# A change to a kernel

A Trainium2 kernel in raw Bass for eight cores. Each change is traced through the code before it is run; then its result is given, and at the end why.

## The inputs

From the reference program:

~~~python
D_MODEL = 1024
BATCH = 32
SEQ = 256
DEPTH = 2
DEC_BATCH = 4
DEC_SEQ = 2048
PAST_LEN = 256
GRID_W = 64
POOL_WIDTH = D_MODEL // 4
POOL_GROUPS = 4
POOL_GROUP_DIM = POOL_WIDTH // POOL_GROUPS
POOL_WINDOWS = (2, 4, 8, 16)
HY_WIDTH = D_MODEL // 4
HY_ORDER = 2
HY_DIRS = 2
HY_BANDS = 16
HY_EMB = 1 + 2 * HY_BANDS
HY_FFN = 64
HY_SHORT = 3
HY_TARGET = 1e-2
HY_FAST = 0.3
HY_SLOW = 1.5
NA_HEAD_DIM = 64
NA_WIDTH = D_MODEL // 2
NA_HEADS = NA_WIDTH // NA_HEAD_DIM
NA_MAX_KH = 8
NA_KW = 16
MIX_WIDTH = POOL_WIDTH + HY_WIDTH + NA_WIDTH
IN_WIDTH = POOL_WIDTH + (HY_ORDER + 1) * HY_WIDTH + 3 * NA_WIDTH
D_FF = 4 * D_MODEL
N_MOD = 6
NORM_EPS = 1e-6
Q_BLOCK = 128
def setup_inputs(seed: int = 0) -> dict:
    key = jax.random.key(seed)
    ks = jax.random.split(key, 32)
    f32 = jnp.float32
    D = D_MODEL
    def nrm(k, shape, scale):
        return scale * jax.random.normal(k, shape, f32)
    return {
        "x_prompt": nrm(ks[0], (BATCH, SEQ, D), 1.0),
        "x_sample": nrm(ks[1], (DEC_BATCH, DEC_SEQ, D), 1.0),
        "cache_k": nrm(ks[2], (DEC_BATCH, DEPTH, PAST_LEN, NA_HEADS, NA_HEAD_DIM), 1.0),
        "cache_v": nrm(ks[3], (DEC_BATCH, DEPTH, PAST_LEN, NA_HEADS, NA_HEAD_DIM), 1.0),
        "c": nrm(ks[4], (DEC_BATCH, D), 1.0),
        "c_ctx": nrm(ks[5], (D,), 1.0),
        "norm1_g": 1.0 + nrm(ks[6], (DEPTH, D), 0.02),
        "norm2_g": 1.0 + nrm(ks[7], (DEPTH, D), 0.02),
        "w_mod": nrm(ks[8], (DEPTH, D, N_MOD * D), 0.5 * D ** -0.5),
        "b_mod": nrm(ks[9], (DEPTH, N_MOD * D), 0.01),
        "w_in": nrm(ks[10], (DEPTH, D, IN_WIDTH), D ** -0.5),
        "pool_w": nrm(ks[11], (DEPTH, POOL_GROUPS, POOL_GROUP_DIM, POOL_GROUP_DIM), POOL_GROUP_DIM ** -0.5),
        "pool_scale": 1.0 + nrm(ks[12], (DEPTH, POOL_WIDTH), 0.1),
        "hy_conv_w": nrm(ks[13], (DEPTH, HY_SHORT, (HY_ORDER + 1) * HY_WIDTH), HY_SHORT ** -0.5),
        "hy_conv_b": nrm(ks[14], (DEPTH, (HY_ORDER + 1) * HY_WIDTH), 0.01),
        "hy_f1_w": nrm(ks[15], (DEPTH, HY_EMB, HY_FFN), 2.0 * HY_EMB ** -0.5),
        "hy_f1_b": nrm(ks[16], (DEPTH, HY_FFN), 0.1),
        "hy_f1_freq": 1.0 + nrm(ks[17], (DEPTH, HY_FFN), 0.1),
        "hy_f2_w": nrm(ks[18], (DEPTH, HY_FFN, HY_FFN), 2.0 * HY_FFN ** -0.5),
        "hy_f2_b": nrm(ks[19], (DEPTH, HY_FFN), 0.1),
        "hy_f2_freq": 1.0 + nrm(ks[20], (DEPTH, HY_FFN), 0.1),
        "hy_f3_w": nrm(ks[21], (DEPTH, HY_FFN, HY_DIRS * HY_ORDER * HY_WIDTH), HY_FFN ** -0.5),
        "hy_bias": nrm(ks[22], (DEPTH, HY_ORDER, HY_WIDTH), 0.1),
        "q_norm_g": 1.0 + nrm(ks[23], (DEPTH, NA_HEAD_DIM), 0.02),
        "k_norm_g": 1.0 + nrm(ks[24], (DEPTH, NA_HEAD_DIM), 0.02),
        "rel_bias": nrm(ks[25], (DEPTH, NA_HEADS, 2 * NA_MAX_KH - 1, 2 * NA_KW - 1), 0.1),
        "w_out": nrm(ks[26], (DEPTH, MIX_WIDTH, D), MIX_WIDTH ** -0.5),
        "w_up": nrm(ks[27], (DEPTH, D, D_FF), D ** -0.5),
        "w_down": nrm(ks[28], (DEPTH, D_FF, D), D_FF ** -0.5),
    }
~~~

## The kernel

This version passes the check below. Parts that the changes do not touch are left out, as marked.

~~~python
import numpy as np
import ml_dtypes
import concourse.bass as bass
import concourse.mybir as mybir
from concourse.bass_utils import run_bass_kernel_spmd
F32 = mybir.dt.float32
BF16 = mybir.dt.bfloat16
ALU = mybir.AluOpType
AF = mybir.ActivationFunctionType
AX = mybir.AxisListType
NPBF = ml_dtypes.bfloat16
D = 1024
NT = 2048
# ... lines 14 to 23 left out
PL = 94
# ... lines 25 to 30 left out
class Arena:
# ... lines 32 to 34 left out
        self.persist = self.BASE
# ... lines 36 to 53 left out
    def s(self, name, shape, dt):
        t = self._alloc(name, shape, dt, self.cur)
        self.cur += self._bytes(shape, dt)
        assert self.cur <= self.TOP, f"SBUF overflow at {name}: {self.cur}"
        return t
    def reset(self, to=None):
        self.cur = self.persist if to is None else to
    def at(self, name, shape, dt, off):
        return self._alloc(name, shape, dt, off)
    def mark(self):
        return self.cur
# ... lines 65 to 79 left out
        self.base = 0
    def at(self, n):
        return self.base + n
def build_nc():
    nc = bass.Bass("TRN2", target_bir_lowering=False)
    def din(name, shape, dt=F32):
        return nc.dram_tensor(name, list(shape), dt, kind="ExternalInput").ap()
# ... lines 87 to 95 left out
    f3_w = din("f3_w", [2, 64, 1024])
    small = din("small", [128, NV])
    sfilt_d = din("sfilt", [128, 4])
    gqk = din("gqk", [2, 128, 1024])
    gcol = din("gcol", [2, 128, 2])
    cachek = din("cachek", [2, 256, 512])
# ... lines 102 to 106 left out
    bias_d = din("biasbank", [2, 8, 128, 60 * 64], BF16)
# ... lines 108 to 116 left out
    v_out = nc.dram_tensor("vout", [2, NT, 512], F32, kind="ExternalOutput").ap()
    khat = nc.dram_tensor("khat", [2, 2, 8, 128, 1024], F32, kind="Internal").ap()
    pe, act, dve, pool, sp = nc.tensor, nc.scalar, nc.vector, nc.gpsimd, nc.sync
    A = Arena(nc)
# ... lines 121 to 125 left out
    BANKS = [psG[:, 0:512], psG[:, 512:1024], psO[:, :], psS0[:, 0:512], psS0[:, 512:1024],
# ... lines 127 to 145 left out
    def sig(name):
        if name not in sigs:
            sigs[name] = Sig(nc, name)
        return sigs[name]
    def closes(**counts):
        for name, n in counts.items():
            sigs[name].base += n
# ... lines 153 to 166 left out
    sp.dma_start(out=smallt[:, :], in_=small).then_inc(const_ld.h, 16)
    sp.dma_start(out=sfilt[:, :], in_=sfilt_d).then_inc(const_ld.h, 16)
    sp.dma_start(out=identb[:, :], in_=identb_d).then_inc(const_ld.h, 16)
    sp.dma_start(out=identf[:, :], in_=identf_d).then_inc(const_ld.h, 16)
    sp.dma_start(out=onesm[:, :], in_=onesm_d).then_inc(const_ld.h, 16)
# ... lines 172 to 177 left out
    wn_ld = sig("wn_ld")
    def pool_prefetch(kind, l, hh=0, parts=(0, 1, 2)):
        if kind == "pool":
            pool.dma_start(out=WN[:, :, 0:256], in_=wsrc(w_in[l], 0, D, 0, 256)).then_inc(wn_ld.h, 16)
            return 1
        if kind == "attn":
            for part in parts:
                c0 = 1024 + part * 512 + hh * 256
                pool.dma_start(out=WN[:, :, part * 256:(part + 1) * 256],
                               in_=wsrc(w_in[l], 0, D, c0, c0 + 256)).then_inc(wn_ld.h, 16)
            return len(parts)
        pool.dma_start(out=WN[:, :, :], in_=wsrc(w_in[l], 0, D, 256, 1024)).then_inc(wn_ld.h, 16)
        return 1
    ada_mm = sig("ada_mm")
    pm = BANKS[6]
    def pe_ada(wmt, j0, ncols, silu_c):
# ... lines 194 to 197 left out
        m.then_inc(ada_mm.h, 1)
    NADA = 6
    def prologue():
# ... lines 201 to 214 left out
        rstd, tmpn = norm_scratch(A.mark())
        wm = [A.s(f"wm{i}", [128, 8, 512], BF16) for i in range(2)]
        rnf_off = A.mark()
# ... lines 218 to 221 left out
        kst = [A.s(f"kst{i}", [128, 2, 512], F32) for i in range(2)]
# ... lines 223 to 229 stand in the diff
        fb = A.s("fb", [128, 2], F32)
        SB = [BANKS[0], BANKS[1]]
        EB, OB = BANKS[0], BANKS[1]
        KB = [BANKS[4], BANKS[5]]
# ... lines 234 to 237 left out
        flt_ld, w3_ld, wnt_ld, dec_ld = sig("flt_ld"), sig("w3_ld"), sig("wnt_ld"), sig("dec_ld")
# ... lines 239 to 245 stand in the diff
            sig("fb_done"), sig("kd_mm"), sig("kd_ev"), sig("abs_done"), sig("kn_mm"))
        rnf_done, rn_done, u_done, ad_done, ad_sub = (
            sig("rnf_done"), sig("rn_done"), sig("u_done"), sig("ad_done"), sig("ad_sub"))
# ... lines 249 to 257 stand in the diff
                sp.dma_start(out=w1[:, l * 64:(l + 1) * 64], in_=f1_w[l]).then_inc(flt_ld.h, 16)
            sp.wait_ge(w2_zero.h, w2_zero.at(1))
# ... lines 260 to 294 left out
        def pool_prog():
            def slab(sl):
                if sl >= 2:
                    pool.wait_ge(ada_mm.h, ada_mm.at(sl - 1))
                pool.dma_start(out=wm[sl % 2][:, :, :],
# ... lines 300 to 306 stand in the diff
                slab(sl)
# ... lines 308 to 320 left out
            return n_wn
        def pe_prog():
            def ada(sl):
                if sl == 0:
                    pe.wait_ge(silu_done.h, silu_done.at(1))
                pe.wait_ge(wm_ld[sl % 2].h, wm_ld[sl % 2].at(16 * (sl // 2 + 1)))
                pe_ada(wm[sl % 2], sl * 4, 4, silu_c)
            def taps(l, t):
# ... lines 329 to 340 stand in the diff
                    pe.wait_ge(wnt_ld.h, wnt_ld.at(16))
# ... lines 342 to 344 left out
                for cb in range(2):
                    m = pe.matmul(NB[cb], lhsT=wn[:, t, :], rhs=absk[g % 2][:, cb * 512:(cb + 1) * 512],
# ... lines 347 to 417 left out
        def act_prog():
# ... lines 419 to 434 left out
            def filters(n):
# ... lines 436 to 438 left out
                act.copy(out=ke[:, :], in_=EB).then_inc(ke_ev.h, 1)
                act.wait_ge(ko_mm.h, ko_mm.at(n + 1))
                act.copy(out=ko[:, :], in_=OB).then_inc(ko_ev.h, 1)
# ... lines 442 to 444 left out
            for n in range(16):
# ... lines 446 to 449 left out
                elif n == 8:
                    scale(1)
            for n in range(16, 32):
                filters(n)
                if n in (18, 20, 22, 24):
# ... lines 455 to 457 left out
                    act_squares(b, range(0, 8, 2))
# ... lines 459 to 461 left out
                if n in (24, 26, 28, 30):
                    for k in range(8):
# ... lines 464 to 469 stand in the diff
            for li in range(2):
# ... lines 471 to 554 left out
        n_wn = pool_prog()
# ... lines 556 to 558 left out
        closes(wm_ld0=16 * NADA // 2, wm_ld1=16 * NADA // 2, x_tr=32, x_ev0=16, x_ev1=16, flt_ld=80, w3_ld=32, wnt_ld=16, dec_ld=16, ada_mm=NADA, wn_ld=16 * n_wn)
        norm_closes(4)
        stage_barrier()
    def ada_rest(l, j0, j1):
        dve.tensor_tensor(out=modv[:, l, j0:j1], in0=pm[:, j0:j1], in1=sm(l * PL + C_BMOD + j0, j1 - j0),
                          op=ALU.add).then_inc(mod_sum.h, 1)
        mod_sum.base += 1
    def ada_scale(l, which):
        cg, cs = ((C_N1G, 8), (C_N2G, 32))[which]
        dve.wait_ge(mod_sum.h, mod_sum.base)
# ... lines 569 to 574 left out
    def norm_scratch(where=None):
        o = A.mark() if where is None else where
        rstd = [A.at(f"rstd{i}", [128, 512], F32, o + 2048 * i) for i in range(2)]
        tmpn = [A.at(f"tmpn{i}", [128, 512], F32, o + 4096 + 2048 * i) for i in range(2)]
# ... lines 579 to 587 stand in the diff
        bs = slice(b * 512, (b + 1) * 512)
        for k in ks:
# ... lines 590 to 619 left out
        closes(sqa_done=4, sqd_done=n_sqd, ssq_mm=4, ln_done=4, rstd_done=4, xs_done=32, hn_done=32)
    wo_ld, wo_mm, x_upd = sig("wo_ld"), sig("wo_mm"), sig("x_upd")
    def wout_load(l, wo, rows):
        for n, row0 in enumerate(rows):
            pool.dma_start(out=wo[:, 2 * n:2 * n + 2, :],
                           in_=wsrc(w_out[l], row0, row0 + 256, 0, D)).then_inc(wo_ld.h, 16)
        wo_ld.base += 16 * len(rows)
    def pe_wout(ys, wo):
        pe.wait_ge(wo_ld.h, wo_ld.base)
        for n in range(32):
            dc, b = n // 4, n % 4
            if n >= 4:
                pe.wait_ge(x_upd.h, x_upd.at(n - 3))
            for kc in range(4):
                m = pe.matmul(BANKS[n % 4], lhsT=wo[:, kc, dc * 128:(dc + 1) * 128],
                              rhs=ys[kc // 2][:, kc % 2, b * 512:(b + 1) * 512], start=(kc == 0), stop=(kc == 3))
            m.then_inc(wo_mm.h, 1)
    def dve_wout(l, gate_col):
        for n in range(32):
            dc, b = n // 4, n % 4
            bs = slice(b * 512, (b + 1) * 512)
            dve.wait_ge(wo_mm.h, wo_mm.at(n + 1))
# ... lines 642 to 647 stand in the diff
        ypT = A.s("ypT", [128, 2, NT], BF16)
        apool = A.s("apool", [128, 4, 3, 4, 128], BF16)
        wblk = A.s("wblk", [128, 2, 128], BF16)
        upool = A.s("upool", [128, 16, 256], BF16)
        pooledT = A.s("pooledT", [128, 2, NT], BF16)
        apool_ld, wblk_zero, wblk_ld = sig("apool_ld"), sig("wblk_zero"), sig("wblk_ld")
        up_mm, up_ev0, up_ev1 = sig("pup_mm"), sig("pup_ev0"), sig("pup_ev1")
        band_mm, band_ev0, band_ev1 = sig("band_mm"), sig("band_ev0"), sig("band_ev1")
        yp_mm, yp_ev = sig("yp_mm"), sig("yp_ev")
# ... lines 657 to 668 stand in the diff
            pe.wait_ge(wn_ld.h, wn_ld.base)
# ... lines 670 to 704 left out
        def act_prog():
            for i in range(0, 16, 2):
                act.wait_ge(up_mm.h, up_mm.at(i + 1))
                act.copy(out=upool[:, i, :], in_=BANKS[0][:, 0:256]).then_inc(up_ev0.h, 1)
# ... lines 709 to 713 left out
            for n in range(8):
                b, gp = n // 2, n % 2
                act.wait_ge(yp_mm.h, yp_mm.at(n + 1))
                act.activation(out=ypT[:, gp, b * 512:(b + 1) * 512], in_=BANKS[n % 4], func=AF.Identity,
                               scale=sm(lo + C_PSC + gp)).then_inc(yp_ev.h, 1)
# ... lines 719 to 729 left out
        n_wn = pool_prog()
        pe_prog()
        act_prog()
        dve_prog()
        closes(apool_ld=16, wblk_zero=1, wblk_ld=64, pup_mm=16, pup_ev0=8, pup_ev1=8, band_mm=16, band_ev0=8,
               band_ev1=8, yp_mm=8, yp_ev=8, wn_ld=16 * n_wn)
        stage_barrier()
        return ypT
    def attn_phase(l, hh, ypT):
        A.reset()
        kept = A.s("kept", [128, 2, NT], BF16)
# ... lines 741 to 763 stand in the diff
        QKB = [BANKS[3], BANKS[4], BANKS[5]]
        VB = [BANKS[0], BANKS[1]]
        QTB, KTB = psT[:, 0:256], psO[:, :].bitcast(BF16)[:, 0:256]
        def bc64(t, first, n, width):
            a_ = t[:, :]
            return bass.AP(tensor=a_.tensor, offset=a_.offset + first, ap=[[width, 128], [1, n], [0, 64]])
        ebt_ld = [sig(f"ebt_ld{i}") for i in range(4)]
        gk_ld, gt_ld, kc_ld, vc_ld = sig("gk_ld"), sig("gt_ld"), sig("kc_ld"), sig("vc_ld")
        kc_tr, kct_done, qk_mm, v_mm = sig("kc_tr"), sig("kct_done"), sig("qk_mm"), sig("v_mm")
        gprod_done, v_ev, va_done, ss_done, rs_done = (
            sig("gprod_done"), sig("v_ev"), sig("va_done"), sig("ss_done"), sig("rs_done"))
# ... lines 775 to 802 stand in the diff
            def half(q):
                c0 = 3072 + (hh * 6 + q) * 256
                if q >= 2:
                    pool.wait_ge(ada_mm.h, ada_mm.at(q - 1))
                pool.dma_start(out=wmh[q % 2][:, :, :],
                               in_=wsrc(w_mod[l], 0, D, c0, c0 + 256)).then_inc(wm_ld[q % 2].h, 16)
            for q in range(min(2, NHALF)):
                half(q)
            pool.wait_ge(gk_ld.h, gk_ld.at(16))
            for i in range(16):
                p2 = i % 2
                if i in (5, 7, 9, 11) and NHALF:
# ... lines 815 to 829 stand in the diff
                                         in_=kc_tok[:, t, c * 128:(c + 1) * 128], identity=identb[:, :])
                m.then_inc(kc_tr.h, 1)
            pe.wait_ge(wn_ld.h, wn_ld.base)
            def mm(i):
                ts_ = slice(i * 128, (i + 1) * 128)
                if i >= 3:
                    pe.wait_ge(knr_done.h, knr_done.at(i - 2))
                for k in range(8):
                    m = pe.matmul(QKB[i % 3], lhsT=hT[:, k, ts_], rhs=WN[:, k, 0:512], start=(k == 0),
                                  stop=(k == 7))
                m.then_inc(qk_mm.h, 1)
                if i >= 2:
                    pe.wait_ge(v_ev.h, v_ev.at(i - 1))
                for k in range(8):
                    m = pe.matmul(VB[i % 2][:, 0:256], lhsT=hT[:, k, ts_], rhs=WN[:, k, 512:768],
                                  start=(k == 0), stop=(k == 7))
# ... lines 846 to 854 stand in the diff
                                     identity=identb[:, :])
                m.then_inc(q_tr.h, 1)
                if i >= 1:
                    pe.wait_ge(kt_done.h, kt_done.at(i))
                for c in range(2):
                    m = pe.transpose(out=KTB[:, c * 128:(c + 1) * 128],
                                     in_=qkb[i % 3][:, 256 + c * 128:256 + (c + 1) * 128], identity=identb[:, :])
# ... lines 862 to 873 stand in the diff
                    pe_ada(wmh[q % 2], 24 + (hh * 6 + q) * 2, 2, silu_c)
            tr(15)
        def act_qkv():
            def cached():
                act.wait_ge(kc_tr.h, kc_tr.at(1))
                act.wait_ge(gt_ld.h, gt_ld.at(16))
                for t in range(2):
                    act.activation(out=KcT[:, :, t * 128:(t + 1) * 128],
                                   in_=psT[:, t * 256:(t + 1) * 256].rearrange("p (c k) -> p c k", c=2),
                                   func=AF.Identity, scale=gtmp[:, 0:1]).then_inc(kct_done.h, 1)
            def kt(i):
# ... lines 885 to 887 left out
                act.activation(out=KT[:, :, i * 128:(i + 1) * 128],
                               in_=KTB.rearrange("p (c t) -> p c t", c=2), func=AF.Identity,
                               scale=gprod[:, 0:1]).then_inc(kt_done.h, 1)
            for i in range(16):
                p2 = i % 2
                act.wait_ge(qk_mm.h, qk_mm.at(i + 1))
                if i >= 2:
# ... lines 895 to 908 stand in the diff
                act.activation(out=rs[p2][:, :], in_=ss[p2][:, :], func=AF.Ln, scale=1.0 / 64.0,
                               bias=eps_ap).then_inc(ln_ss.h, 1)
                act.wait_ge(ln_ss.h, ln_ss.at(i + 1))
                act.activation(out=rs[p2][:, :], in_=rs[p2][:, :], func=AF.Exp,
                               scale=-0.5).then_inc(rs_done.h, 1)
                hl, part = i // 4, i % 4
                if part == 0:
                    act.wait_ge(ebt_ld[hl].h, ebt_ld[hl].at(16))
                act.activation(out=ebt[hl][:, part * 960:(part + 1) * 960],
                               in_=ebt[hl][:, part * 960:(part + 1) * 960], func=AF.Exp).then_inc(eb_exp.h, 1)
            kt(14)
            kt(15)
        def dve_qkv():
            dve.memset(Vaug[:, :, :, 64:65], 1.0)
            dve.wait_ge(gt_ld.h, gt_ld.at(16))
            dve.tensor_tensor(out=gprod[:, :], in0=gtmp[:, 0:1], in1=gtmp[:, 1:2],
                              op=ALU.mult).then_inc(gprod_done.h, 1)
            def qt(i):
                dve.wait_ge(q_tr.h, q_tr.at(i + 1))
                dve.tensor_copy(out=QT[:, :, i * 128:(i + 1) * 128],
                                in_=QTB.rearrange("p (c t) -> p c t", c=2)).then_inc(qt_done.h, 1)
            for i in range(16):
                p2 = i % 2
# ... lines 932 to 941 left out
                dve.tensor_tensor(out=qkb[i % 3][:, :].rearrange("p (h c) -> p h c", h=8),
                                  in0=QKB[i % 3].rearrange("p (h c) -> p h c", h=8),
                                  in1=bc64(rs[p2], 0, 8, 8), op=ALU.mult).then_inc(qkb_done.h, 1)
                if i >= 2:
                    dve.wait_ge(kn_done.h, kn_done.at(i - 1))
                dve.tensor_tensor(out=knr[p2][:, :].rearrange("p (h c) -> p h c", h=4),
                                  in0=QKB[i % 3][:, 256:512].rearrange("p (h c) -> p h c", h=4),
                                  in1=bc64(rs[p2], 4, 4, 8), op=ALU.mult).then_inc(knr_done.h, 1)
            qt(14)
            qt(15)
            if NHALF:
                dve.wait_ge(ada_mm.h, ada_mm.at(NHALF))
                ada_rest(l, 24 + hh * 12, 36 + hh * 12)
                if hh == 1:
# ... lines 956 to 961 left out
        pe.wait_ge(vc_ld.h, vc_ld.at(16))
# ... lines 963 to 985 stand in the diff
        step_of = {kind_n: s for s, kind_n in enumerate(STEPS)}
        last_key = [keys_of(i)[-1] for i in range(16)]
        last_use = [key_rows(j)[1] // 2 - 1 for j in range(16)]
        def head(hl):
            return hl // 2, slice((hl % 2) * 64, (hl % 2 + 1) * 64)
        def values_at(s):
            if not LAG <= s < 80 + LAG:
# ... lines 993 to 1015 stand in the diff
                pe.wait_ge(bm_done.h, bm_done.at(hl * 16 + last_key[i] + 1))
                if i % 4 == 0:
                    pe.wait_ge(sc_exp.h, sc_exp.at(hl * 20 + step_of["ctx", i // 4] + 1))
                    if u >= 2:
                        pe.wait_ge(yt_done.h, yt_done.at(u - 1))
                out = psOs[u % 2][:, (i % 4) * 65:(i % 4 + 1) * 65]
                for n, j in enumerate(keys_of(i)):
                    c0 = PAD + 128 * i - 64 * key_rows(j)[0]
                    pe.matmul(out, lhsT=PT[(hl * 16 + j) % NPT][:, c0:c0 + 128], rhs=Vaug[:, j, hl, :],
                              start=(n == 0), stop=False)
                for t in range(2):
                    m = pe.matmul(out, lhsT=PTc[u % 3][:, t, (i % 4) * 128:(i % 4 + 1) * 128], rhs=Vc[:, t, hl, :],
                                  start=False, stop=(t == 1))
                m.then_inc(pv_mm.h, 1)
# ... lines 1030 to 1036 left out
        def act_core():
            for s in range(80):
                hl, (kind, j) = s // 20, STEPS[s % 20]
                act.wait_ge(sc_mm.h, sc_mm.at(s + 1))
# ... lines 1041 to 1046 left out
                else:
                    g = hl * 16 + j
                    n = (key_rows(j)[1] - key_rows(j)[0]) * 64
                    if g >= NPT:
                        g_ = g - NPT
                        act.wait_ge(pv_mm.h, pv_mm.at(g_ // 16 * 16 + last_use[g_ % 16] + 1))
                    act.activation(out=PT[g % NPT][:, PAD:PAD + n], in_=psS[s % 3][:, 0:n], func=AF.Exp,
                                   scale=0.125).then_inc(sc_exp.h, 1)
        def dve_core():
            for t in PT:
                dve.memset(t[:, 0:PAD], 0.0)
            def out(u):
                o = psOs[u % 2][:, 0:260].rearrange("p (i c) -> p i c", c=65)
                hl, i0 = u // 4, u % 4 * 4
                dve.wait_ge(pv_mm.h, pv_mm.at(u * 4 + 4))
                dve.reciprocal(out=rcp[u % 2][:, :].rearrange("p (i c) -> p i c", c=1),
                               in_=o[:, :, 64:65]).then_inc(rcp_done.h, 1)
                dve.wait_ge(rcp_done.h, rcp_done.at(u + 1))
                dve.tensor_tensor(out=ytok[:, i0:i0 + 4, hl * 64:(hl + 1) * 64], in0=o[:, :, 0:64],
                                  in1=bc64(rcp[u % 2], 0, 4, 4), op=ALU.mult).then_inc(yt_done.h, 1)
            for s in range(80 + LAG):
                if s < 80:
                    hl, (kind, j) = s // 20, STEPS[s % 20]
                    if kind == "key":
                        n = (key_rows(j)[1] - key_rows(j)[0]) * 64
                        p = PT[(hl * 16 + j) % NPT][:, PAD:PAD + n]
                        dve.wait_ge(sc_exp.h, sc_exp.at(s + 1))
                        dve.tensor_tensor(out=p, in0=p, in1=ebt[hl][:, bias_col(j):bias_col(j) + n],
                                          op=ALU.mult).then_inc(bm_done.h, 1)
# ... lines 1076 to 1085 stand in the diff
        y_tr, y_ev0, y_ev1 = sig("y_tr"), sig("y_ev0"), sig("y_ev1")
        YB = [psT[:, 0:512], psO[:, :].bitcast(BF16)[:, 0:512], BANKS[5].bitcast(BF16)[:, 0:512],
              BANKS[6].bitcast(BF16)[:, 0:512]]
        def y_place(g):
            return ynaT[:, :, g * 256:(g + 1) * 256].rearrange("p c (i t) -> p c i t", i=2)
        def y_bank(g):
            return YB[g % 4].rearrange("p (c i t) -> p c i t", c=2, i=2)
        def pe_out():
# ... lines 1094 to 1102 left out
            if hh == 0:
# ... lines 1104 to 1106 left out
        def act_out():
            for g in range(0, 8, 2):
                act.wait_ge(y_tr.h, y_tr.at(g + 1))
                act.copy(out=y_place(g), in_=y_bank(g)).then_inc(y_ev0.h, 1)
# ... lines 1111 to 1119 left out
        closes(y_tr=8, y_ev0=4, y_ev1=4)
# ... lines 1121 to 1124 left out
    def hyena_phase(l, ynaT):
        A.reset()
        A.s("kept", [128, 2, NT], BF16)
        lo = l * PL
# ... lines 1129 to 1134 left out
        sp.dma_start(out=tab[:, 0, :, :], in_=tab_d[0].rearrange("p (a m) -> p a m", a=8)).then_inc(tab_ld.h, 16)
        sp.dma_start(out=tab[:, 1, :, :], in_=tab_d[1].rearrange("p (a m) -> p a m", a=8)).then_inc(tab_ld.h, 16)
        mark = A.mark()
# ... lines 1138 to 1185 left out
        closes(hu_mm=24, hu_ev=48, cv_step=18, cv_done=6)
        stage_barrier()
        A.reset(mark)
        WN_OFF = HT_OFF + 32768
        wo = A.at("wo", [128, 4, D], BF16, WN_OFF)
# ... lines 1191 to 1220 left out
        def every_other(t, cc, t0_, n=512):
            a_ = t[:, cc, t0_:t0_ + 1]
# ... lines 1223 to 1330 left out
        def dve_fft():
# ... lines 1332 to 1338 left out
            for o in range(2):
# ... lines 1340 to 1344 left out
                for j in range(8):
# ... lines 1346 to 1359 left out
                    def twice(r):
                        a_ = k[:, :, r, :]
# ... lines 1362 to 1417 left out
        closes(z_tr=16, z_ev0=8, z_ev1=8, f_mm=16, od_ev=16, xpm_done=16, u_done=16, uv_done=16, y_done=16, pm_done=32,
               ie_mm=16, io_mm=32, gst_done=16, ze_new=8, zo_new=8)
# ... lines 1420 to 1427 left out
    def mlp_phase(l, ys, wo):
# ... lines 1429 to 1437 left out
        up_mm, relu_done, sq_done, dn_mm, xm_upd = (
# ... lines 1439 to 1451 left out
        def pool_prog():
            def load(n):
                fg, kind, hf = loads[n]
# ... lines 1455 to 1475 left out
            n_wn = 0
# ... lines 1477 to 1482 left out
            for fg in range(4):
# ... lines 1484 to 1500 left out
                if fg == 0 and l + 1 < 2:
                    n_wn = pool_prefetch("pool", l + 1) + pool_prefetch("attn", l + 1, 0, (1, 2))
            return n_wn
        def pe_prog():
# ... lines 1505 to 1531 left out
            for fg in range(4):
# ... lines 1533 to 1554 left out
                for n in range(32):
# ... lines 1556 to 1558 left out
                    if dc >= 4 and wts[1] is None:
                        wts[1] = tile(fg, "dn", 1)
                    if n >= 4:
                        pe.wait_ge(xm_upd.h, xm_upd.at(fg * 32 + n - 3))
# ... lines 1563 to 1571 left out
                        ssq(b - 1, 1)
            if l == 0:
# ... lines 1574 to 1581 stand in the diff
                    act.wait_ge(sq_done.h, sq_done.at(g - 1))
                act.activation(out=rl[g % 2][:, :], in_=BANKS[g % 4], func=AF.Relu).then_inc(relu_done.h, 1)
# ... lines 1584 to 1603 left out
                act_shift(l, 1, 3, g - 8, tmpn)
            for g in range(16, 128):
# ... lines 1606 to 1613 stand in the diff
                        act_shift(l + 1, 0, b - 1, k, tmpn)
            act_rstd(3, QB[1], rstd)
            for k in range(8):
                act_shift(l + 1, 0, 3, k, tmpn)
        def dve_prog():
            for n in range(32):
# ... lines 1620 to 1622 left out
                dve.scalar_tensor_tensor(out=xT[:, dc, bs], in0=BANKS[n % 4], scalar=modv[:, l, 16 + dc:17 + dc],
                                         in1=xT[:, dc, bs], op0=ALU.mult, op1=ALU.add).then_inc(x_upd.h, 1)
# ... lines 1625 to 1628 left out
        def dve_down():
            for fg in range(4):
                for n in range(32):
                    dc, b = place(fg, "dn", n)
                    if l == 0 and fg == 1 and n == 12:
                        dve.wait_ge(ada_mm.h, ada_mm.at(6))
# ... lines 1635 to 1649 left out
        n_wn = pool_prog()
# ... lines 1651 to 1658 left out
        closes(up_mm=128, relu_done=128, act_done=128, dn_mm=128, xm_upd=128, wn_ld=16 * n_wn, ada_mm=NSLAB,
               wo_mm=32, x_upd=32)
# ... lines 1661 to 1665 left out
    def store_y():
# ... lines 1667 to 1681 left out
        def act_prog():
            for i in range(NTILE):
# ... lines 1684 to 1686 left out
                act.copy(out=yst[i % 2][:, 0:512], in_=BANKS[0]).then_inc(yo_ev0.h, 1)
# ... lines 1688 to 1702 left out
        dve_prog()
        sp_prog()
    prologue()
    for l in range(2):
        ypT = pool_phase(l)
        attn_phase(l, 0, ypT)
        ynaT = attn_phase(l, 1, None)
        ys, wo = hyena_phase(l, ynaT)
        mlp_phase(l, ys, wo)
    store_y()
    return nc
# ... lines 1714 to 1746 left out
def _pool_consts(L, nblk):
# ... lines 1748 to 1750 left out
    for g, wd in enumerate((2, 4, 8, 16)):
        lo = np.clip(tl - wd // 2, 0, L - 1)
# ... lines 1753 to 1766 left out
def _bias_bank(rel_bias, sample):
    out = np.full((2, 8, 128, 60 * 64), np.nan, np.float32)
    for j in range(16):
        lo, hi = key_rows(j)
# ... lines 1771 to 1783 left out
        c0 = bias_col(j)
# ... lines 1785 to 1804 left out
def make_in_maps(inp):
# ... lines 1806 to 1814 left out
    gqk = np.zeros((2, 128, 1024), np.float32)
    for l in range(2):
        gqk[l, :, 0:512] = np.tile(g["q_norm_g"][l], 8)[None, :]
        gqk[l, :, 512:1024] = np.tile(g["k_norm_g"][l], 8)[None, :]
    shared["gqk"] = gqk
    gcol = np.zeros((2, 128, 2), np.float32)
    for l in range(2):
        gcol[l, :, 0] = np.tile(g["q_norm_g"][l], 2)
        gcol[l, :, 1] = np.tile(g["k_norm_g"][l], 2)
# ... lines 1824 to 1827 left out
    for core in range(8):
# ... lines 1829 to 1832 left out
        for l in range(2):
            lo = l * PL
# ... lines 1835 to 1884 left out
~~~

## The check

Each version is built for the chip and then run in the instruction-level simulator with its race detector on. The run must end, and the outputs must be finite and agree with the reference within bounds. A version can fail by a data race, a semaphore race, a deadlock, NaN or inf, wrong values, a read of memory that it has not written, or a refusal by the build. The simulator fills memory that was never written with NaN and refuses most reads of bytes that still belong to an earlier tile. The race detector takes semaphore waits and drains, with what follows from them, as order. Queue order serves between TensorE's matmuls and transposes, except in the row-tile case below; on another engine it does not order a compute instruction's write after an earlier compute instruction's read, whatever the distance. It also counts as data races, when nothing orders them, two engines on one PSUM bank and 32-partition quadrant, reads included; two matmuls from different row tiles of one tiling mode into one bank and quadrant; and two Pool instructions in which different Q7 cores both read or both write the same 16 partitions, the cores being counted from each operand's start partition. A wait on an engine's compute instruction covers its earlier compute instructions. Most reads of SBUF or PSUM bytes last written under another tensor's name are refused, padding included.

## Change 1, to the kernel above

~~~diff
--- before.py
+++ after.py
@@ -223,7 +223,7 @@
         h2_off = A.mark()
         h2 = A.s("h2", [128, NT], BF16)
         xst = [A.at("xst0", [128, D], F32, rnf_off), A.at("xst1", [128, D], F32, h2_off)]
-        w3 = A.s("w3", [128, 1024], BF16)
+        w3 = [A.s(f"w3{i}", [128, 1024], BF16) for i in range(2)]
         w1 = A.s("w1", [33, 128], F32)
         w2 = A.s("w2", [128, 128], F32)
         sigm = A.s("sigm", [128, 8], F32)
@@ -239,7 +239,7 @@
         fw_ld = [sig(f"fw_ld{i}") for i in range(NR)]
         kh_st = [sig("kh_st0"), sig("kh_st1")]
         x_ld = [sig(f"x_ld{i}") for i in range(2)]
-        sg_done, silu_done, w2_zero = sig("sg_done"), sig("silu_done"), sig("w2_zero")
+        sg_done, silu_done, w2_zero, w3_zero = sig("sg_done"), sig("silu_done"), sig("w2_zero"), sig("w3_zero")
         sine_mm, sine_pre, sine_dve, sine_red, h_done = (
             sig("sine_mm"), sig("sine_pre"), sig("sine_dve"), sig("sine_red"), sig("h_done"))
         fb_done, kd_mm, kd_ev, abs_done, kn_mm = (
@@ -249,9 +249,9 @@
         ke_mm, ko_mm, ke_ev, ko_ev, kst_done, mod_done = (
             sig("ke_mm"), sig("ko_mm"), sig("ke_ev"), sig("ko_ev"), sig("kst_done"), sig("mod_done"))
         x_tr, x_ev0, x_ev1 = sig("x_tr"), sig("x_ev0"), sig("x_ev1")
-        def tokens(l, tile):
-            a_ = h2[l * 64:(l + 1) * 64, 256 * (tile % 8) + tile // 8:256 * (tile % 8) + tile // 8 + 1]
-            return bass.AP(tensor=a_.tensor, offset=a_.offset, ap=[[a_.ap[0][0], 64], [2, 128]])
+        def tokens(tile):
+            a_ = h2[:, 256 * (tile % 8) + tile // 8:256 * (tile % 8) + tile // 8 + 1]
+            return bass.AP(tensor=a_.tensor, offset=a_.offset, ap=[[a_.ap[0][0], 128], [2, 128]])
         def sp_prog():
             sp.dma_start(out=zT[:, :], in_=zT_d).then_inc(flt_ld.h, 16)
             for l in range(2):
@@ -300,7 +300,7 @@
                                in_=wsrc(w_mod[0], 0, D, sl * 512, (sl + 1) * 512)).then_inc(wm_ld[sl % 2].h, 16)
             slab(0)
             for l in range(2):
-                pool.dma_start(out=w3[l * 64:(l + 1) * 64, :], in_=f3_w[l]).then_inc(w3_ld.h, 16)
+                pool.dma_start(out=w3[l][l * 64:(l + 1) * 64, :], in_=f3_w[l]).then_inc(w3_ld.h, 16)
             slab(1)
             n_wn = pool_prefetch("pool", 0) + pool_prefetch("attn", 0, 0, (1, 2))
             for sl in range(2, NADA):
@@ -329,12 +329,12 @@
                 g = l * 16 + t
                 if g == 0:
                     pe.wait_ge(w3_ld.h, w3_ld.at(32))
+                    pe.wait_ge(w3_zero.h, w3_zero.at(2))
                     pe.wait_ge(h_done.h, h_done.at(2))
                 for cb in range(2):
                     if g >= 1:
                         pe.wait_ge(kd_ev.h, kd_ev.at(2 * g - 1 + cb))
-                    pe.matmul(KB[cb], lhsT=tokens(l, t), rhs=w3[l * 64:(l + 1) * 64, cb * 512:(cb + 1) * 512],
-                              start=True, stop=True).then_inc(kd_mm.h, 1)
+                    pe.matmul(KB[cb], lhsT=tokens(t), rhs=w3[l][:, cb * 512:(cb + 1) * 512], start=True, stop=True).then_inc(kd_mm.h, 1)
             def norm(l, t):
                 g = l * 16 + t
                 if g == 0:
@@ -464,6 +464,8 @@
                         act_shift(0, 0, (n - 24) // 2, k, tmpn)
         def dve_prog():
             dve.memset(w2[:, :], 0.0).then_inc(w2_zero.h, 1)
+            for l in range(2):
+                dve.memset(w3[l][(1 - l) * 64:(2 - l) * 64, :], 0.0).then_inc(w3_zero.h, 1)
             dve.wait_ge(sg_done.h, sg_done.at(1))
             dve.tensor_tensor(out=silu_c[:, :], in0=sigm[:, :], in1=sm(C_COND, 8),
                               op=ALU.mult).then_inc(silu_done.h, 1)
@@ -579,9 +581,11 @@
         if where is None:
             A.reset(o + 8192)
         return rstd, tmpn
-    def act_squares(b, ks):
+    def act_squares(b, ks, ready=None):
         bs = slice(b * 512, (b + 1) * 512)
         for k in ks:
+            if ready is not None:
+                act.wait_ge(ready[0], ready[1] + k)
             i = act.activation(out=hT[:, k, bs], in_=xT[:, k, bs], func=AF.Square)
         i.then_inc(sqa_done.h, 1)
     def dve_squares(b, ks):
@@ -642,6 +646,23 @@
             dve.scalar_tensor_tensor(out=xT[:, dc, bs], in0=BANKS[n % 4],
                                      scalar=modv[:, l, gate_col + dc:gate_col + dc + 1], in1=xT[:, dc, bs],
                                      op0=ALU.mult, op1=ALU.add).then_inc(x_upd.h, 1)
+    EBT_OFF = A.persist + 43200
+    def attn_tables():
+        ebt = [A.at(f"ebt{i}", [128, 60 * 64], BF16, EBT_OFF + 7680 * i) for i in range(4)]
+        o = EBT_OFF + 4 * 7680
+        return (ebt, A.at("kc_tok", [128, 2, 256], BF16, o), A.at("gkrow", [128, 256], F32, o + 1024),
+                A.at("gtmp", [128, 2], F32, o + 2048))
+    def sp_attn_tables(l, hh):
+        ebt, _, gkrow, gtmp = attn_tables()
+        sp.dma_start(out=gkrow[:, :], in_=gqk[l, :, 512:768]).then_inc(sig("gk_ld").h, 16)
+        sp.dma_start(out=gtmp[:, :], in_=gcol[l]).then_inc(sig("gt_ld").h, 16)
+        for hl in range(4):
+            sp.dma_start(out=ebt[hl][:, :], in_=bias_d[l, hh * 4 + hl]).then_inc(sig(f"ebt_ld{hl}").h, 16)
+    def pool_attn_tables(l, hh):
+        kc_tok = attn_tables()[1]
+        pool.dma_start(out=kc_tok[:, :, :],
+                       in_=cachek[l].rearrange("(t p) c -> p t c", p=128)[:, :, hh * 256:(hh + 1) * 256]
+                       ).then_inc(sig("kc_ld").h, 16)
     def pool_phase(l):
         A.reset()
         lo = l * PL
@@ -657,12 +678,15 @@
         def sp_prog():
             sp.dma_start(out=apool[:, :, :, :, :],
                          in_=apool_d.rearrange("p (a r g t) -> p a r g t", a=4, r=3, g=4)).then_inc(apool_ld.h, 16)
+            assert A.mark() <= EBT_OFF
+            sp_attn_tables(l, 0)
         def pool_prog():
             pool.wait_ge(wblk_zero.h, wblk_zero.at(1))
             for g in range(4):
                 gp, gl = g // 2, g % 2
                 pool.dma_start(out=wblk[gl * 64:(gl + 1) * 64, gp, gl * 64:(gl + 1) * 64],
                                in_=pool_w[l, g]).then_inc(wblk_ld.h, 16)
+            pool_attn_tables(l, 0)
             pool.wait_ge(up_mm.h, up_mm.at(16))
             return pool_prefetch("attn", l, 0, (0,))
         def pe_prog():
@@ -741,23 +765,21 @@
         QT = A.s("QT", [128, 2, NT], BF16)
         KT = A.s("KT", [128, 2, NT], BF16)
         Vaug = A.s("Vaug", [128, 16, 4, 65], BF16)
-        kc_tok = A.s("kc_tok", [128, 2, 256], BF16)
         KcT = A.s("KcT", [128, 2, 256], BF16)
         Vc = A.s("Vc", [128, 2, 4, 65], BF16)
         ytok = A.s("ytok", [128, 16, 256], BF16)
         gprod = A.s("gprod", [128, 1], F32)
-        gkrow = A.s("gkrow", [128, 256], F32)
-        ebt_off = A.mark()
-        ebt = [A.s(f"ebt{i}", [128, 60 * 64], BF16) for i in range(4)]
-        markB = A.mark()
-        gtmp = A.s("gtmp", [128, 2], F32)
+        ebt, kc_tok, gkrow, gtmp = attn_tables()
+        ebt_off, markB = EBT_OFF, EBT_OFF + 4 * 7680
+        assert A.mark() <= EBT_OFF
+        A.reset(markB + 2080)
         sq = [A.s(f"sq{i}", [128, 512], F32) for i in range(2)]
         ss = [A.s(f"ss{i}", [128, 8], F32) for i in range(2)]
         rs = [A.s(f"rs{i}", [128, 8], F32) for i in range(2)]
         knr = [A.s(f"knr{i}", [128, 256], F32) for i in range(2)]
-        kn = [A.s(f"kn{i}", [128, 256], F32) for i in range(2)]
+        kn = [A.s(f"kn{i}", [128, 256], F32) for i in range(3)]
         qkb = [A.s(f"qkb{i}", [128, 512], BF16) for i in range(3)]
-        vf = [A.s(f"vf{i}", [128, 256], F32) for i in range(2)]
+        vf = [A.s(f"vf{i}", [128, 256], F32) for i in range(3)]
         wmh = [A.s(f"wmh{i}", [128, 8, 256], BF16) for i in range(2)] if l == 0 else []
         wm_ld = [sig(f"wm_ld{i}") for i in range(2)]
         NHALF = 6 if l == 0 else 0
@@ -775,28 +797,25 @@
         sq_done, qkb_done, knr_done, kn_done, q_tr, k_tr, qt_done, kt_done = (
             sig("sq_done"), sig("qkb_done"), sig("knr_done"), sig("kn_done"), sig("q_tr"), sig("k_tr"),
             sig("qt_done"), sig("kt_done"))
-        v_st = [sig("v_st0"), sig("v_st1")]
-        k_st = [sig("k_st0"), sig("k_st1")]
+        v_st = [sig(f"v_st{i}") for i in range(3)]
+        k_st = [sig(f"k_st{i}") for i in range(3)]
         ln_ss, eb_exp = sig("ln_ss"), sig("eb_exp")
         def sp_qkv():
-            sp.dma_start(out=gkrow[:, :], in_=gqk[l, :, 512:768]).then_inc(gk_ld.h, 16)
-            sp.dma_start(out=gtmp[:, :], in_=gcol[l]).then_inc(gt_ld.h, 16)
-            for hl in range(4):
-                sp.dma_start(out=ebt[hl][:, :], in_=bias_d[l, hh * 4 + hl]).then_inc(ebt_ld[hl].h, 16)
+            if hh == 1:
+                sp_attn_tables(l, hh)
             for i in range(16):
                 ts_ = slice(i * 128, (i + 1) * 128)
                 sp.wait_ge(v_ev.h, v_ev.at(i + 1))
-                sp.dma_start(out=v_out[l, ts_, hh * 256:(hh + 1) * 256], in_=vf[i % 2][:, :]).then_inc(v_st[i % 2].h, 16)
+                sp.dma_start(out=v_out[l, ts_, hh * 256:(hh + 1) * 256], in_=vf[i % 3][:, :]).then_inc(v_st[i % 3].h, 16)
                 sp.wait_ge(kn_done.h, kn_done.at(i + 1))
                 sp.dma_start(out=k_out[l, ts_, hh * 256:(hh + 1) * 256],
-                             in_=kn[i % 2][:, :]).then_inc(k_st[i % 2].h, 16)
-            for i in range(2):
-                sp.wait_ge(v_st[i].h, v_st[i].at(128))
-                sp.wait_ge(k_st[i].h, k_st[i].at(128))
+                             in_=kn[i % 3][:, :]).then_inc(k_st[i % 3].h, 16)
+            for i in range(3):
+                sp.wait_ge(v_st[i].h, v_st[i].at(16 * len(range(i, 16, 3))))
+                sp.wait_ge(k_st[i].h, k_st[i].at(16 * len(range(i, 16, 3))))
         def pool_qkv():
-            pool.dma_start(out=kc_tok[:, :, :],
-                           in_=cachek[l].rearrange("(t p) c -> p t c", p=128)[:, :, hh * 256:(hh + 1) * 256]
-                           ).then_inc(kc_ld.h, 16)
+            if hh == 1:
+                pool_attn_tables(l, hh)
             pool.dma_start(out=Vc[:, :, :, :],
                            in_=cachev[l].rearrange("(t p) (h c) -> p t h c", p=128, c=65)[:, :, hh * 4:(hh + 1) * 4, :]
                            ).then_inc(vc_ld.h, 16)
@@ -815,15 +834,16 @@
                     half((i - 1) // 2)
                 pool.wait_ge(v_ev.h, v_ev.at(i + 1))
                 pool.tensor_copy(out=Vaug[:, i, :, 0:64],
-                                 in_=vf[p2][:, :].rearrange("p (h c) -> p h c", h=4)).then_inc(va_done.h, 1)
+                                 in_=vf[i % 3][:, :].rearrange("p (h c) -> p h c", h=4)).then_inc(va_done.h, 1)
                 pool.wait_ge(knr_done.h, knr_done.at(i + 1))
-                if i >= 2:
-                    pool.wait_ge(k_st[p2].h, k_st[p2].at(16 * (i // 2)))
-                pool.tensor_tensor(out=kn[p2][:, :], in0=knr[p2][:, :], in1=gkrow[:, :],
+                if i >= 3:
+                    pool.wait_ge(k_st[i % 3].h, k_st[i % 3].at(16 * (i // 3)))
+                pool.tensor_tensor(out=kn[i % 3][:, :], in0=knr[p2][:, :], in1=gkrow[:, :],
                                    op=ALU.mult).then_inc(kn_done.h, 1)
         def pe_qkv():
             def cached():
                 pe.wait_ge(kc_ld.h, kc_ld.at(16))
+                pe.wait_ge(qt_done.h, qt_done.at(6))
                 for t in range(2):
                     for c in range(2):
                         m = pe.transpose(out=psT[:, (t * 2 + c) * 128:(t * 2 + c + 1) * 128],
@@ -846,9 +866,9 @@
                 m.then_inc(v_mm.h, 1)
             def tr(i):
                 pe.wait_ge(qkb_done.h, qkb_done.at(i + 1))
-                if i == 0:
+                if i == 6:
                     pe.wait_ge(kct_done.h, kct_done.at(2))
-                else:
+                if i >= 1:
                     pe.wait_ge(qt_done.h, qt_done.at(i))
                 for c in range(2):
                     m = pe.transpose(out=QTB[:, c * 128:(c + 1) * 128], in_=qkb[i % 3][:, c * 128:(c + 1) * 128],
@@ -862,12 +882,12 @@
                 m.then_inc(k_tr.h, 1)
             mm(0)
             mm(1)
-            cached()
             for i in range(1, 16):
                 if i + 1 < 16:
                     mm(i + 1)
-                if i >= 1:
-                    tr(i - 1)
+                tr(i - 1)
+                if i == 6:
+                    cached()
                 if i >= 4 and i % 2 == 0 and NHALF:
                     q = i // 2 - 2
                     pe.wait_ge(wm_ld[q % 2].h, wm_ld[q % 2].at(16 * (q // 2 + 1)))
@@ -895,14 +915,14 @@
                     act.wait_ge(ss_done.h, ss_done.at(i - 1))
                 act.activation(out=sq[p2][:, :], in_=QKB[i % 3], func=AF.Square).then_inc(sq_done.h, 1)
                 act.wait_ge(v_mm.h, v_mm.at(i + 1))
-                if i >= 2:
-                    act.wait_ge(v_st[p2].h, v_st[p2].at(16 * (i // 2)))
-                    act.wait_ge(va_done.h, va_done.at(i - 1))
-                act.copy(out=vf[p2][:, :], in_=VB[p2][:, 0:256]).then_inc(v_ev.h, 1)
-                if i == 1:
-                    cached()
+                if i >= 3:
+                    act.wait_ge(v_st[i % 3].h, v_st[i % 3].at(16 * (i // 3)))
+                    act.wait_ge(va_done.h, va_done.at(i - 2))
+                act.copy(out=vf[i % 3][:, :], in_=VB[p2][:, 0:256]).then_inc(v_ev.h, 1)
                 if i >= 2:
                     kt(i - 2)
+                if i == 7:
+                    cached()
                 act.wait_ge(ss_done.h, ss_done.at(i + 1))
                 if i >= 2:
                     act.wait_ge(knr_done.h, knr_done.at(i - 1))
@@ -963,23 +983,19 @@
         closes(ebt_ld0=16, ebt_ld1=16, ebt_ld2=16, ebt_ld3=16, gk_ld=16, gt_ld=16, kc_ld=16, vc_ld=16, kc_tr=1,
                kct_done=2, qk_mm=16, v_mm=16, gprod_done=1, v_ev=16, va_done=16, ss_done=16, rs_done=16,
                sq_done=16, qkb_done=16, knr_done=16, kn_done=16, q_tr=16, k_tr=16, qt_done=16, kt_done=16,
-               v_st0=128, v_st1=128, k_st0=128, k_st1=128, ln_ss=16, eb_exp=16, ada_mm=NHALF)
+               v_st0=96, v_st1=80, v_st2=80, k_st0=96, k_st1=80, k_st2=80, ln_ss=16, eb_exp=16, ada_mm=NHALF)
         for s_ in wm_ld:
             s_.base += 16 * (NHALF // 2)
         stage_barrier()
         A.reset(markB)
-        n_wn = pool_prefetch("attn", l, 1) if hh == 0 else pool_prefetch("hyena", l)
-        wn_ld.base += 16 * n_wn
-        if hh == 0:
-            wo = A.at("wo", [128, 4, D], BF16, ebt_off)
-            pool.wait_ge(sig("bm_done").h, sig("bm_done").at(32))
-            wout_load(l, wo, (0, 512))
         NPT, PAD, LAG = 8, 64, 2
         PT = [A.s(f"PT{i}", [128, PAD + 768], BF16) for i in range(NPT)]
         PTc = [A.s(f"PTc{i}", [128, 2, 512], BF16) for i in range(3)]
+        KZ = [[A.s(f"KZ{h}_{i}", [128, 256], BF16) for i in range(3)] for h in range(2)]
         rcp = [A.s(f"rcp{i}", [128, 4], F32) for i in range(2)]
         psS = [psS0[:, :], psS1[:, :], psG[:, :]]
         psOs = [psO[:, :], psT[:, :].bitcast(F32)]
+        kz_zero, kz_done = sig("kz_zero"), sig("kz_done")
         sc_mm, sc_exp, bm_done, pv_mm, rcp_done, yt_done = (
             sig("sc_mm"), sig("sc_exp"), sig("bm_done"), sig("pv_mm"), sig("rcp_done"), sig("yt_done"))
         STEPS = [("ctx", u // 5) if u % 5 == 0 else ("key", u - 1 - u // 5) for u in range(20)]
@@ -993,23 +1009,53 @@
                 return []
             hl, (kind, j) = (s - LAG) // 20, STEPS[(s - LAG) % 20]
             return [(hl, i) for i in range(16) if kind == "key" and last_key[i] == j]
+        def pool_core():
+            for s in range(80):
+                hl, (kind, j) = s // 20, STEPS[s % 20]
+                c, pr = head(hl)
+                if s in (0, 10):
+                    h = s // 10
+                    for t in KZ[h]:
+                        pool.memset(t[(1 - h) * 64:(2 - h) * 64, :], 0.0).then_inc(kz_zero.h, 1)
+                if s >= 3:
+                    pool.wait_ge(sc_mm.h, sc_mm.at(s - 2))
+                if kind == "ctx":
+                    pool.tensor_copy(out=KZ[hl % 2][s % 3][pr, :], in_=KcT[pr, c, :]).then_inc(kz_done.h, 1)
+                else:
+                    pool.tensor_copy(out=KZ[hl % 2][s % 3][pr, 0:128],
+                                     in_=KT[pr, c, j * 128:(j + 1) * 128]).then_inc(kz_done.h, 1)
+                if s in (5, 13, 17):
+                    if hh == 0:
+                        wn_ld.base += 16 * pool_prefetch("attn", l, 1, ((5, 13, 17).index(s),))
+                    elif s == 5:
+                        wn_ld.base += 16 * pool_prefetch("hyena", l)
+                if s == 50 and hh == 0:
+                    pool.wait_ge(bm_done.h, bm_done.at(32))
+                    wout_load(l, wo, (0, 512))
+        if hh == 0:
+            wo = A.at("wo", [128, 4, D], BF16, ebt_off)
         def pe_core():
+            pe.wait_ge(kz_zero.h, kz_zero.at(3))
             def scores(s):
                 hl, (kind, j) = s // 20, STEPS[s % 20]
-                c, pr = head(hl)
+                c = hl // 2
+                keys = KZ[hl % 2][s % 3]
+                if s == 20:
+                    pe.wait_ge(kz_zero.h, kz_zero.at(6))
+                pe.wait_ge(kz_done.h, kz_done.at(s + 1))
                 if s >= 3:
                     pe.wait_ge(sc_exp.h, sc_exp.at(s - 2))
                 if kind == "ctx":
                     for t in range(2):
-                        m = pe.matmul(psS[s % 3][:, t * 512:(t + 1) * 512], lhsT=KcT[pr, c, t * 128:(t + 1) * 128],
-                                      rhs=QT[pr, c, j * 512:(j + 1) * 512], start=True, stop=True)
+                        m = pe.matmul(psS[s % 3][:, t * 512:(t + 1) * 512], lhsT=keys[:, t * 128:(t + 1) * 128],
+                                      rhs=QT[:, c, j * 512:(j + 1) * 512], start=True, stop=True)
                 else:
                     lo, hi = key_rows(j)
                     n = (hi - lo) * 64
                     for c0 in range(0, n, 512):
                         c1 = min(n, c0 + 512)
-                        m = pe.matmul(psS[s % 3][:, c0:c1], lhsT=KT[pr, c, j * 128:(j + 1) * 128],
-                                      rhs=QT[pr, c, lo * 64 + c0:lo * 64 + c1], start=True, stop=True)
+                        m = pe.matmul(psS[s % 3][:, c0:c1], lhsT=keys[:, 0:128],
+                                      rhs=QT[:, c, lo * 64 + c0:lo * 64 + c1], start=True, stop=True)
                 m.then_inc(sc_mm.h, 1)
             def values(hl, i):
                 u = hl * 4 + i // 4
@@ -1076,10 +1122,11 @@
                 for hl, i in values_at(s):
                     if i % 4 == 3:
                         out(hl * 4 + i // 4)
+        pool_core()
         pe_core()
         act_core()
         dve_core()
-        closes(sc_mm=80, sc_exp=80, bm_done=64, pv_mm=64, rcp_done=16, yt_done=16)
+        closes(kz_zero=6, kz_done=80, sc_mm=80, sc_exp=80, bm_done=64, pv_mm=64, rcp_done=16, yt_done=16)
         stage_barrier()
         A.reset(markB)
         ynaT = A.s("ynaT", [128, 2, NT], BF16) if hh == 0 else kept
@@ -1574,8 +1621,7 @@
                 ssq(3, 1)
         def act_prog():
             def squares(b):
-                act.wait_ge(x_upd.h, x_upd.at(8 * b + 8))
-                act_squares(b, range(8))
+                act_squares(b, range(8), (x_upd.h, x_upd.at(8 * b + 1)))
             def relu(g):
                 act.wait_ge(up_mm.h, up_mm.at(g + 1))
                 if g >= 2:
@@ -1606,8 +1652,7 @@
                 relu(g)
         def act_next_norm():
             for b in range(4):
-                act.wait_ge(xm_upd.h, xm_upd.at(96 + 8 * b + 8))
-                act_squares(b, range(8))
+                act_squares(b, range(8), (xm_upd.h, xm_upd.at(96 + 8 * b + 1)))
                 if b >= 1:
                     act_rstd(b - 1, QB[(b - 1) % 2], rstd)
                     for k in range(8):
~~~

### Trace

1. The hunks, in order.
- `w3` becomes two tiles, `w3_zero` is new, and `tokens` loses `l`. `taps` contracts 128 partitions, and DVE zeroes half of each `w3` tile.
- `act_squares` may wait per `k` (callers `squares`, `act_next_norm`).
- `attn_tables` puts `ebt0..3`, `kc_tok`, `gkrow` and `gtmp` at `EBT_OFF`. They are loaded in `pool_phase` for hh=0 and in `attn_phase` for hh=1.
- `kn`, `vf`, `k_st` and `v_st` go from 2 to 3 slots.
- `cached()` moves on PE (from before the loop to i=6) and on ACT (i=1 to i=7).
- `pool_core` is new, with `KZ`, `kz_zero` and `kz_done`. Scores contract 128 partitions, and the WN and `wo` loads move into `pool_core`.

2. `w3`. Layer 0: DMA writes `w3[0][0:64]` and the memset covers `w3[0][64:128]`. Layer 1: DMA writes `w3[1][64:128]` and the memset covers 0:64. Is every byte PE reads written and ordered? `w3_ld.at(32)` and `w3_zero.at(2)` stand before g=0, and later g follow on the same queue. `tokens(0)` starts at column 0, step 2, 128 elements; tile 15 starts at 256*7+1 and ends at 2047. The `h2` rows of both layers are covered by `h_done.at(2)`, which already served l=1. The other layer's rows meet zeros. Operands are bf16 with K=128, N=512, one bank each. Closed.

3. `act_squares`. For b=0, k=0 the wait is `x_upd.at(1)`; for b=3, k=7 it is at(25)+7=32. `xm_upd` runs from 97 to 128. The old wait 8b+8 shows that eight updates finish column block b. The order of dc inside the block is in left-out lines (1620-1622, `place`). Does an earlier start overwrite `hT` under a reader? At `xm_upd` 97 the down matmuls of fg 3 have begun. That PE issues them after the fg 3 up matmuls rests on left-out lines (1533-1554). An ascending dc is the natural reading, though it is not printed.

4. Table offsets. Attention, in bytes: kept, QT, KT 24576; Vaug 8320 gives 32896; KcT 33920; Vc 1040 padded to 1056 gives 34976; ytok 43168; gprod padded to 32 gives 43200. That equals `EBT_OFF` exactly, so `assert A.mark() <= EBT_OFF` holds with 32-byte padding. The 2080 likewise equals 1024+1024+32. Pool phase: 8192+12288+512+8192+8192 = 37376, below 43200, so the early loads touch none of its tiles. A `stage_barrier()` ends the prologue; the ending of `mlp_phase` is left out.

5. Space. Attention ends at 43200+30720+2080+23680 = 99680 above persist, up 2048. Core: 73920+13312+6144+3072+64 = 96512. TOP and persist are left out, so the total cannot be formed.

6. Names. `sp_attn_tables` writes handles from its own `attn_tables()` call; `attn_phase` reads handles from another. Do both carry one name? The strings, shapes and offsets agree, but `_alloc` is left out. If it hands out a fresh name per call, every ebt read is refused; if it keys on name and offset, the reads match. The passing code reuses "kept" and "wo", so repeated names are handled somehow, without showing which way. This stays an open risk.

7. Table semaphores. The pool phase raises `gk_ld`, `gt_ld`, `ebt_ld*` and `kc_ld` by 16 before attention's `closes` moves their bases. Attention hh=0 waits at(16) and closes 16; hh=1 loads afterwards. One DMA per semaphore and stage, so no wait has two possible sources.

8. Three slots. i=3: ACT waits `v_st[0].at(16)` (store 0) and `va_done.at(1)` (copy 0). i=15: slot 0, at(80), five earlier stores, `va_done.at(13)`, meaning copy 12. Pool's `kn` wait is likewise 16*(i//3). Drains are 96, 80 and 80, matching `closes`. Closed.

9. `cached()` on PE. It writes psT columns 0..511 after `qt_done.at(6)`, so DVE's reads 0..5 of that bank are over. `tr(6)` waits `kct_done.at(2)` before writing QTB. Is there a cycle? At PE i=6, mm(7) and tr(5) are issued before `cached()`. ACT i=7 needs `qk_mm` 8, `v_mm` 8 and `k_tr` 6, all issued, then waits `kc_tr`. PE needs DVE's `qt(5)`. If that call sits in DVE's trip 7, it must precede the wait on `rs_done` 8, which ACT raises only after `cached()`. Lines 932-941 are left out. A placement after the sum of squares, mirroring ACT's `kt(i - 2)` before `ss_done`, ends without a cycle. The printed lines do not prove a deadlock.

10. `KZ` initialisation. KZ[0] rows 64:128 are zeroed at s=0, KZ[1] rows 0:64 at s=10. PE waits `kz_zero.at(3)` at the start and at(6) at s=20. A context step copies all 256 columns and a key step 128; PE reads just those. hl=2 reuses KZ[0] with head rows 0:64, as hl=0 did. `QT[:, c, ...]` is fully written by `qt(0..15)`, so the zero rows multiply finite data.

11. `KZ` reuse. s=3 waits `sc_mm.at(1)`, scores 0 done, before overwriting slot 0; s=79 waits at(77), scores 76, and 76%3 = 79%3 = 1. PE waits `kz_done.at(s+1)`. Pool may run three steps ahead of the scores, so neither starves.

12. Q7 cores. The Trainium skill's GPSIMD page warns that consecutive Pool instructions are no barrier between cores. Every Pool operand here covers 0:64 or 64:128, input and output starting alike, so each 16-partition group keeps one core through the stage. Full-width Pool instructions lie before the barrier. There is no conflict.

13. Row tiles. The former scores used 64 rows at partitions 0 or 64; now all start at 0 with 128, which removes row-tile switching. psS banks remain guarded by `sc_exp.at(s-2)`.

14. Moved loads. hh=0 issues parts 0, 1, 2 at s=5, 13, 17, adding 48 to `wn_ld.base`; hh=1 issues one load at s=5. WN's readers ended before the barrier. At s=50 Pool waits `bm_done.at(32)`, produced by s=39 work, while Pool has seen `sc_mm` 48. `wo` covers ebt0 and 512 bytes of ebt1, both finished at bm 32. `wo` is bound before `pool_core()` is called.

15. Weighing. No printed line yields a definite fault. Ranked open risks: the naming of the thrice-made tables, which would be refused on every schedule; the place of `qt(5)`; space. The exact 43200 and 2080 suggest an author who knows the allocator. The riskiest new access is PE's read of `KZ`, closed by `pe.wait_ge(kz_done.h, kz_done.at(s + 1))` and the `kz_zero` waits. The forecast is a pass.

Verdict before the run: it passes the check (chance of passing: 66 in 100).

### Result

The version read memory that it had not written, or went out of bounds.

~~~text
RuntimeError: Attempt to read data for sbuf tensor gtmp_85_3170 (id: 90) accessed memory that's potentially conflicting with
  - gtmp_63_2686 (line 40, 
~~~

## Trying a fix

Step 6 found this. The suffixes count tensors: `gtmp_63` is `sp_attn_tables`' own; seven more for `pool_attn_tables`, eight attention tiles and seven tables give `gtmp_85`, which attention reads. The message is cut after `gtmp_63_2686`. Loader and reader need one handle, so `attn_tables` must create its tiles once.

~~~diff
--- before.py
+++ after.py
@@ -648,9 +648,13 @@
                                      op0=ALU.mult, op1=ALU.add).then_inc(x_upd.h, 1)
     EBT_OFF = A.persist + 43200
+    table_tiles = []
     def attn_tables():
-        ebt = [A.at(f"ebt{i}", [128, 60 * 64], BF16, EBT_OFF + 7680 * i) for i in range(4)]
-        o = EBT_OFF + 4 * 7680
-        return (ebt, A.at("kc_tok", [128, 2, 256], BF16, o), A.at("gkrow", [128, 256], F32, o + 1024),
-                A.at("gtmp", [128, 2], F32, o + 2048))
+        if not table_tiles:
+            o = EBT_OFF + 4 * 7680
+            table_tiles.extend((
+                [A.at(f"ebt{i}", [128, 60 * 64], BF16, EBT_OFF + 7680 * i) for i in range(4)],
+                A.at("kc_tok", [128, 2, 256], BF16, o), A.at("gkrow", [128, 256], F32, o + 1024),
+                A.at("gtmp", [128, 2], F32, o + 2048)))
+        return table_tiles
     def sp_attn_tables(l, hh):
         ebt, _, gkrow, gtmp = attn_tables()
~~~

All four table kinds are now loaded and read under one handle, in both phases and layers. Tiles laid over them in between do no harm, because every half reloads the tables before reading them, as `WN` is reloaded after `wo` overlaps it. Offsets, counts and space stay the same. The remaining risk is a fault hidden behind this early stop: the place of `qt(5)` in the left-out lines, or the earlier squares. A pass is more likely than not. Chance of passing: 76 in 100.

The patched version passed the check.

The run confirms that one handle for loader and reader satisfies the check; the patched version was not run on a chip. The patch only quiets the check: addresses, DMAs and waits stay as the failing version had them, so the program does the same. It gives up no overlap and no part of the change. The count from 63 to 85 supposes no allocation in the left-out lines between; it fits but is not proven. No hunk was tested alone.

## Why change 1 failed

The check's statement gives the rule: most reads of SBUF or PSUM bytes last written under another tensor's name are refused, whatever the address. Before the change, `attn_phase` allocated each table once, and its own loaders and readers shared that handle.

On a chip the address would be the same and `gt_ld.at(16)` orders the load, so by the code only the checker objects.

The trace in hindsight. Step 6 reached the place but left it open: "The passing code reuses "kept" and "wo", so repeated names are handled somehow, without showing which way." Reuse of a label string shows only that repeats build. The printed code said more: each `attn_tables()` call runs `A.at` again, which returns `self._alloc(...)`. With `_alloc` left out, a separate tensor per call was the natural reading but not a proven one; the message settles it. Carrying the tables' data between two handles was new here.

Step 15 then weighed that risk below neat arithmetic: "The exact 43200 and 2080 suggest an author who knows the allocator." Correct offsets say nothing of names.

Step 7 accepted loads in one phase and waits in the next by counts alone; the counts hold, but the handle differs. Step 3 suspected an ordering, and step 9 a cycle through `qt(5)`; the patched version keeps both pieces of code and passes, so neither fails the check.

To carry over. When a load is moved into an earlier phase, check that loader and reader use the very same tensor object; a helper that allocates on each call gives equal offsets but different names, and this simulator refuses most reads of bytes last written under another tensor's name.
